# A change to a kernel

A Trainium2 kernel in Tile. Each change is traced through the code before it is run; then its result is given, and at the end why.

## The inputs

From the reference program:

~~~python
D_MODEL = 1024
BATCH = 1
SEQ = 256
DEPTH = 2
N_A_LAYERS = DEPTH // 2
N_B_LAYERS = DEPTH - N_A_LAYERS
MLSTM_HEADS = 4
MLSTM_INNER = 2 * D_MODEL
MLSTM_HEAD_DIM = MLSTM_INNER // MLSTM_HEADS
CONV_WIDTH = 4
MLSTM_CHUNK = 128
ATTN_HEADS = 16
ATTN_HEAD_DIM = D_MODEL // ATTN_HEADS
MOBA_BLOCK = 256
MOBA_TOPK = 3
MOBA_QCHUNK = 32
N_EXPERTS = 16
N_GROUPS = 4
EXPERTS_PER_GROUP = N_EXPERTS // N_GROUPS
MOE_TOPK = 2
D_FF_EXPERT = 512
MOE_ROW_BLOCK = 256
DEEPNORM_ALPHA = (2.0 * DEPTH) ** 0.25
DEEPNORM_BETA = (8.0 * DEPTH) ** -0.25
LN_EPS = 1e-5
N_MOD_PER_LAYER = 6
kernel_name = 'hybrid_mlstm_moba_groupmoe'
~~~

The reference program's inputs, by name, type and shape:

~~~text
x: float32 [1, 256, 1024]
c: float32 [1, 1024]
w_ada: float32 [1024, 14336]
b_ada: float32 [14336]
ln_g: float32 [2, 2, 1024]
ln_b: float32 [2, 2, 1024]
a_w_in: float32 [1, 1024, 4096]
a_conv_w: float32 [1, 4, 2048]
a_conv_b: float32 [1, 2048]
a_wq: float32 [1, 4, 512, 512]
a_wk: float32 [1, 4, 512, 512]
a_wv: float32 [1, 4, 512, 512]
a_w_if: float32 [1, 2048, 8]
a_b_if: float32 [1, 8]
a_gn_g: float32 [1, 2048]
a_skip: float32 [1, 2048]
a_w_out: float32 [1, 2048, 1024]
b_w_kv: float32 [1024, 2048]
b_wq: float32 [1, 1024, 1024]
b_wo: float32 [1, 1024, 1024]
moe_w_router: float32 [1024, 16]
moe_b_router: float32 [16]
moe_w_gate: float32 [2, 16, 1024, 512]
moe_w_up: float32 [2, 16, 1024, 512]
moe_w_down: float32 [2, 16, 512, 1024]
~~~

## The kernel

This version passes the check below. Parts that the changes do not touch are left out, as marked.

~~~python
from collections import deque
from contextlib import ExitStack
import numpy as np
import concourse.bass as bass
import concourse.tile as tile
from concourse import mybir
F32 = mybir.dt.float32
F32R = mybir.dt.float32r
BF16 = mybir.dt.bfloat16
I32 = mybir.dt.int32
AF = mybir.ActivationFunctionType
OP = mybir.AluOpType
AX = mybir.AxisListType
PSUM = bass.MemoryType.PSUM
P = 128
D = 1024
S = 256
NT = S // P
KD = D // P
DI = 2048
KI = DI // P
NH = 4
DH = DI // NH
AH = 16
E = 16
NG = 4
F = 512
SLOTS = 64
ALPHA = (2.0 * 2) ** 0.25
EPS = 1e-5
RING = 10
RING2 = 11
EXTRA = 4
RATE = (0.9, 1.2, 1.0)
ON_PE = (2, 4, 12, 6)
WA = 3
WB = 3
AHEAD = 100
FIRST = 300
POOL_LO = 1000
QZ = 3
LO_TAGS = ("yh", "yl", "aT", "shared")
SMALL = 1
FILL = 8, 2, 8
LEAD = 0, 0
PE_ORDER = 1, 0, 4, 3, 2
LAST = (0, 256), (256, 256), (512, 256), (768, 256)
PAST = 8
AT = 2, 6
BACC = dict(dynamic_dma_scratch_size=1024)
BIG = 1e30
def _columns(groups):
    at, span, o = {}, [], 0
    for g, names in enumerate(groups):
        o0 = o
        for n, w in names:
            at[n] = (g, o - o0, w)
            o += w
        span.append((o0, o - o0))
    return at, span, o
PC, PC_SPAN, NPC = _columns(((("c", KD), ("bada", 112), ("lng", 32), ("lnb", 32), ("wr", KD * E), ("br", E)),
                             (("cb", KI), ("gn", KI), ("skip", KI), ("cw", 4 * KI), ("wif", KI * 8), ("bif", 2))))
CS, CS_SPAN, NCS = _columns(((("ident", P), ("sel4", 1), ("iota", SLOTS), ("selr", E)),
                             (("hide", S), ("before", P), ("self", 12)), (("dist", 384),)))
def constants():
# ... lines 66 to 68 left out
    def put(name, v):
        g, o, w = CS[name]
        o += CS_SPAN[g][0]
        a[:, o:o + w] = v
# ... lines 73 to 78 left out
    put("iota", np.arange(SLOTS)[None, :])
    put("sel4", p % 32 == 0)
    m = np.zeros((P, 12))
    for g in range(4):
# ... lines 83 to 92 left out
class Blocks:
    def __init__(self, parts):
        self.parts = parts
    def __getitem__(self, key):
        p, k, n = key
        size = self.parts[0].shape[1]
        i, j = (k, k + 1) if isinstance(k, int) else (k.start, k.stop)
        assert (j - 1) // size == i // size
        return self.parts[i // size][p, i % size if isinstance(k, int) else slice(i % size, (j - 1) % size + 1), n]
def body(tc, **aps):
    with ExitStack() as ctx:
        _body(ctx, tc, **aps)
def _body(ctx, tc, x, w_ada, a_w_in, a_wq, a_wk, a_wv, a_w_out, b_w_kv, b_wq, b_wo, moe_w_gate, moe_w_up,
          moe_w_down, pc, rows, cst, out):
    nc = tc.nc
    V, A, G, T = nc.vector, nc.scalar, nc.gpsimd, nc.tensor
    keep = ctx.enter_context(tc.tile_pool(name="keep", bufs=1))
    small = ctx.enter_context(tc.tile_pool(name="small", bufs=2))
    ring = ctx.enter_context(tc.tile_pool(name="ring", bufs=RING * 2))
    psA = ctx.enter_context(tc.tile_pool(name="psA", bufs=4, space=PSUM))
    psB = ctx.enter_context(tc.tile_pool(name="psB", bufs=4, space=PSUM))
    def bankA(name):
        return psA.tile([P, 512], F32, tag="A", name=name)
    def bankB(name):
        return psB.tile([P, 512], F32, tag="B", name=name)
    cs = {0: keep.tile([P, CS_SPAN[0][1]], F32, name="cs")}
    pk = {0: keep.tile([P, PC_SPAN[0][1]], F32, name="pk")}
    xt = keep.tile([P, NT, D], F32, name="xt")
    rw = keep.tile([P, P], F32, name="rw")
    G.memset(rw, 0.0)
    nc.sync.dma_start(pk[0][:, 0:KD], pc[:, 0:KD])
    def load_x(q):
        nc.sync.dma_start(xt[:, :, 256 * q:256 * q + 256], x[:, 256 * q:256 * q + 256].rearrange("(t p) d -> p t d", p=P))
    def C(name):
        g, o, w = CS[name]
        return cs[g][:, o:o + w]
    def K(name):
        g, o, w = PC[name]
        return pk[g][:, o:o + w]
    def load_group(pool, tiles, spans, src, g, queue=A):
        o, w = spans[g]
        tiles[g] = pool.tile([P, w], F32, name=f"group{len(tiles)}_{w}")
        queue.dma_start(tiles[g], src[:, o:o + w])
    ident = C("ident")
    more, plan = deque(), deque()
    work = []
    count = [0]
    def piece(name, src):
        count[0] += 1
        src = src.rearrange("(k p) n -> p k n", p=P)
        _, k, n = src.shape
        m = min(1024 // n, k)
        parts = []
        for i in range(k // m):
            pool = ring
            if plan and plan[0]:
                pool = more[0]
                more.rotate(-1)
            plan.rotate(-1)
            parts.append(pool.tile([P, m, n], F32, tag="w", name=f"{name}_{i}"))
            nc.sync.dma_start(parts[i], src[:, m * i:m * i + m, :])
        return Blocks(parts)
    def more_rings(stack, n, name, lead, side=None):
        new = [stack.enter_context(tc.tile_pool(name=f"{name}{i}", bufs=1, side=side, reuse_waits="tile")) for i in range(n)]
        more.extendleft(new if side is None else new[::-1])
        make_plan(lead)
        def end():
            for p in new:
                more.remove(p)
            make_plan(0)
        stack.callback(end)
    def make_plan(lead):
        plan.clear()
        if more:
            lead = min(lead, len(more) - 1)
            n, m = 2 * RING + len(more) - lead, len(more) - lead
            plan.extend([1] * lead + [(i + 1) * m // n - i * m // n for i in range(n)])
    def room(name, n):
        return [ring.tile([P, 1024], F32, tag="w", name=f"{name}{i}") for i in range(n)]
    def cols(w, j, name):
        v = [piece(f"{name}_{i}", w[512 * i:512 * i + 512, 512 * j:512 * j + 512]) for i in range(2)]
        return lambda k: v[k // 4][:, k % 4:k % 4 + 2, :]
    turn = [0]
    def split(pool, src, name, dst=None):
        if dst is None:
            dst = pool.tile([P, 2, 2, 512], F32R, tag="whl", name=name)
        turn[0] += 1
        with tc.high_priority(AHEAD):
            A.copy(dst[:, 0], src)
            (G if turn[0] % POOL_LO == 0 else V).tensor_tensor(dst[:, 1], src, dst[:, 0].bitcast(F32), op=OP.subtract)
        return [(dst[:, 0, i, :], dst[:, 1, i, :]) for i in range(2)]
    def split_to(hi, lo, src):
        A.copy(hi, src)
        V.tensor_tensor(lo, src, hi.bitcast(F32), op=OP.subtract)
    def mm3(ps, l, r, start, stop):
        T.matmul(ps, l[0], r[0], start=start, stop=False, skip_group_check=True)
        T.matmul(ps, l[0], r[1], start=False, stop=False, skip_group_check=True)
        T.matmul(ps, l[1], r[0], start=False, stop=stop, skip_group_check=True)
    def dense_cm(pool, w, ks, act, banks, name, part=None):
        for i in range(0, len(ks), 2):
            if part is not None and i not in part:
                continue
            pump()
            ws = split(pool, w(ks[i]), f"{name}{ks[i]}")
            for z in range(2):
# ... lines 198 to 201 left out
                for c in range(4):
                    o = banks[c // 2][:, 256 * (c % 2):256 * (c % 2) + 256]
                    mm3(o, (hi[:, P * c:P * c + P], lo[:, P * c:P * c + P]), (h, l), i + z == 0 and c % 2 == 0, i + z == len(ks) - 1)
    def dense_tm(pool, w, ks, act, banks, name):
        for i in range(0, len(ks), 2):
            pump()
            ws = split(pool, w(ks[i]), f"{name}{ks[i]}")
            for z in range(2):
                if z:
                    pump()
                for t in range(NT):
                    mm3(banks[t], act(i + z, t), ws[z], i + z == 0, i + z == len(ks) - 1)
    mod = keep.tile([P, 14, KD], F32, name="mod")
    coef = keep.tile([P, 8, KD], F32, name="coef")
    csil = K("c")
    epsc = keep.tile([P, 1], F32, name="epsc")
    warm = keep.tile([P, 1], F32, name="warm")
    wr = keep.tile([P, KD * E + E], F32, name="wr")
    rb = keep.tile([P, 2 * E], F32, name="rb")
    G.memset(wr, 0.0)
    ones = keep.tile([P, 1], F32, name="ones")
# ... lines 223 to 227 left out
    before = keep.tile([P, P], BF16, name="before")
    onesq = keep.tile([P, 1], BF16, name="onesq")
    G.memset(onesq, 1.0)
    def shared(name):
        return keep.tile([P, 512], F32, tag="shared", name=name)
    def is_gate(j):
        return j < 12 and j % 3 == 2
    def ada_load(j, hf, i):
        return piece(f"ada{j}_{hf}_{i}", w_ada[512 * i:512 * i + 512, D * j + 512 * hf:D * j + 512 * hf + 512])
    def ada_sum(j, hf, red, accs):
        ps = bankB(f"adaps{j}_{hf}")
# ... lines 239 to 246 left out
        if not is_gate(j):
            mr = small.tile([P, 256], F32, tag="cv", name=f"mr{j}_{hf}")
# ... lines 249 to 258 left out
    def ada_columns(j, hf, mr):
        pt = bankB(f"adat{j}_{hf}")
        q = slice(64 * hf, 64 * hf + 64)
        for b in range(2):
            T.transpose(pt[:, 64 * b:64 * b + 64], mr[q, P * b:P * b + P], ident[q, q])
        k = 4 * hf
        V.tensor_tensor(mod[:, j, k:k + 4].rearrange("p (g b) -> p b g", b=2),
                        pt[:, 0:P].rearrange("p (b g z) -> p b g z", b=2, g=2)[:, :, :, 0],
                        K("bada")[:, 8 * j + k:8 * j + k + 4].rearrange("p (g b) -> p b g", b=2), op=OP.add)
    def ada_end(j, hf, red, accs, delay):
        mr = ada_sum(j, hf, red, accs)
        for _ in range(delay):
            yield 0
        if not is_gate(j):
            ada_columns(j, hf, mr)
    def ada_steps(j, hf, nacc=1, delay=8):
        acc = [work[0].tile([P, 512], F32, tag="adacc", name=f"adacc{j}_{hf}_{i}") for i in range(nacc)]
# ... lines 276 to 286 left out
        for _ in range(delay):
            yield 0
        yield from ada_end(j, hf, ones.to_broadcast([P, 32]), acc, delay // 4)
    def ada_pe(j, hf, delay=2):
        ps = bankB(f"adapp{j}_{hf}")
# ... lines 292 to 296 left out
        pr = work[0].tile([P, 512], F32, tag="adacc", name=f"adapr{j}_{hf}")
        A.copy(pr, ps)
        yield 8
        for _ in range(delay):
            yield 0
        yield from ada_end(j, hf, C("sel4").to_broadcast([P, 32]), [pr], delay)
    def run_all(g):
        for _ in g:
            pass
# ... lines 306 to 308 left out
    def step(g):
        try:
            return next(g)
        except StopIteration:
            return None
    def pump():
        for p in list(tail):
            if step(p[1]) is None:
                tail.remove(p)
        rate[1] = min(rate[1] + rate[0], 4.0)
        while todo and rate[1] >= 1:
            r = step(todo[0][1])
            if r:
                rate[1] -= r
            else:
                tail.append(todo.popleft())
    def ada_all(js=range(14)):
        for q in (tail, todo):
            for p in [p for p in q if p[0] in js]:
                run_all(p[1])
                q.remove(p)
    def queue(js, r):
        rate[0] = r
        todo.extend((j, (ada_pe if j in ON_PE else ada_steps)(j, hf)) for j in js for hf in range(2))
    def gate_rows(j):
        gt = keep.tile([P, D], F32, tag="gate", name=f"gate{j}")
        for h in range(2):
            pg = bankB(f"adag{j}_{h}")
            for g in range(2):
                q = 2 * h + g
                T.matmul(pg[:, 256 * g:256 * g + 256], ident[:, 32 * q:32 * q + 1].to_broadcast([P, P]), gaterow[j],
                         start=True, stop=True)
            A.activation(gt[:, 512 * h:512 * h + 512], pg, AF.Identity, bias=ones)
        return gt
    def coefs(i, ln, jsh, ks=slice(0, KD)):
        sc = coef[:, 2 * i, :]
        sh = coef[:, 2 * i + 1, :]
        V.tensor_scalar(sc[:, ks], mod[:, jsh + 1, ks], 1.0, None, op0=OP.add)
        if ln is None:
            V.tensor_copy(sh[:, ks], mod[:, jsh, ks])
        else:
            V.tensor_tensor(sh, sc, K("lnb")[:, 8 * ln:8 * ln + 8], op=OP.mult)
            V.tensor_tensor(sh, sh, mod[:, jsh, :], op=OP.add)
            V.tensor_tensor(sc, sc, K("lng")[:, 8 * ln:8 * ln + 8], op=OP.mult)
        return sc, sh
    def before_moe(layer):
        jm = 6 * layer + 3
        ada_all((jm - 1, jm, jm + 1))
        gate = gate_rows(jm - 1)
        sc, sh = coefs(1, 2 * layer, jm)
        wk = K("wr").rearrange("p (k e) -> p k e", e=E)
        t = small.tile([P, 2, KD, E], F32, tag="cv", name=f"wrt{layer}")
        for z, m in enumerate((sc, sh)):
            V.tensor_tensor(t[:, z], wk, m.unsqueeze(2).to_broadcast([P, KD, E]), op=OP.mult)
        ps = bankB(f"rb{layer}")
        T.matmul(ps[:, 0:2 * KD * E], ones.to_broadcast([P, P]), t.rearrange("p z k e -> p (z k e)"), start=True, stop=True)
        V.tensor_reduce(rb.rearrange("p (z e) -> p z e", z=2), ps[:, 0:2 * KD * E].rearrange("p (z k e) -> p z e k", z=2, k=KD),
                        axis=AX.X, op=OP.add)
        V.scalar_tensor_tensor(wr[:, 0:KD * E].rearrange("p (k e) -> p k e", e=E), rb[:, 0:E].unsqueeze(1).to_broadcast([P, KD, E]),
                               -1.0 / D, t[:, 0], op0=OP.mult, op1=OP.add)
        return gate
    def ln_rows(ln, t, scale):
        for q in range(2):
            for h in range(2):
                A.activation(t[q][:, 512 * h:512 * h + 512], ln_bank(ln, q, h, bankB), AF.Copy, scale=scale)
        return t
    def ln_bank(ln, q, h, bank):
        pg = bank(f"lnps{ln}_{q}_{h}")
        for z in range(4):
            r = 32 * q + 8 * ln + 4 * h + z
            T.matmul(pg[:, P * z:P * z + P], ident[:, r:r + 1].to_broadcast([P, P]), rw, start=True, stop=True)
        return pg
    def transposed(src, name, k2):
        pt = bankB(f"{name}{k2}")
        for kk in range(2):
            k = 2 * k2 + kk
            for t in range(NT):
                T.transpose(pt[:, 256 * kk + P * t:256 * kk + P * t + P], src[:, t, P * k:P * k + P], ident)
        return pt
    def modulated(src, emit, name):
        for k2 in range(KD // 2):
            pt = transposed(src, name, k2)
            for kk in range(2):
                emit(2 * k2 + kk, pt[:, 256 * kk:256 * kk + 256], k2 % 2)
    def affine(dst, ps, sc, sh, k, odd):
        if odd:
            V.tensor_scalar(dst, ps, sc[:, k:k + 1], sh[:, k:k + 1], op0=OP.mult, op1=OP.add)
        else:
            A.activation(dst, ps, AF.Identity, bias=sh[:, k:k + 1], scale=sc[:, k:k + 1])
    def affine_split(hi, lo, sc, sh, nm):
        def emit(k, ps, odd):
            t = small.tile([P, S], F32, tag="cv", name=f"{nm}{k}")
            affine(t, ps, sc, sh, k, odd)
            split_to(hi[:, k, :], lo[:, k, :], t)
        return emit
    def preload(func):
        ins = A.activation(warm, epsc, func)
        tc.keep_in_program_order(ins)
        return ins.ins
    def rstd_of(dst, var):
        A.activation(dst, var, AF.Sqrt, bias=epsc)
        V.reciprocal(dst, dst)
    def add_gated(t, o, n, y, gate, name, dst=xt):
        c = slice(o, o + n)
        tmp = small.tile([P, 512], F32, tag="lntmp", name=f"lntmp{name}{t}{o}")[:, 0:n]
        V.tensor_tensor(tmp, y, gate[:, c], op=OP.mult)
        V.tensor_tensor(dst[:, t, c], dst[:, t, c], tmp, op=OP.add)
    def ln_stats(src, t, name):
        st = small.tile([P, 4, 6], F32, tag="lnst", name=f"lnst{name}{t}")
        mv = small.tile([P, 2], F32, tag="lnmv", name=f"lnmv{name}{t}")
        rs = small.tile([P, 1], F32, tag="lnrs", name=f"lnrs{name}{t}")
        for i in range(4):
            V.bn_stats(st[:, i, :], src[:, t, 256 * i:256 * i + 256])
        V.bn_aggr(mv, st)
        rstd_of(rs, mv[:, 1:2])
        return mv[:, 0:1], rs
    def normalise(src, t, st, on_act=False):
        if on_act:
            nb = small.tile([P, 1], F32, tag="lnnb", name=f"lnnb{count[0]}_{t}")
            V.scalar_tensor_tensor(nb, st[0], -1.0, st[1], op0=OP.mult, op1=OP.mult)
            return A.activation(xt[:, t, :], src[:, t, :], AF.Identity, bias=nb, scale=st[1])
        return V.tensor_scalar(xt[:, t, :], src[:, t, :], st[0], st[1], op0=OP.subtract, op1=OP.mult)
    def ln_affine(row):
        for t in range(NT):
            G.tensor_tensor(xt[:, t, :], xt[:, t, :], row[0], op=OP.mult)
            G.tensor_tensor(xt[:, t, :], xt[:, t, :], row[1], op=OP.add)
    actx = ExitStack()
    wsp = actx.enter_context(tc.tile_pool(name="wsp", bufs=WA))
    work.append(actx.enter_context(tc.tile_pool(name="worka", bufs=2)))
    pa = actx.enter_context(tc.tile_pool(name="pa", bufs=1))
    pe = actx.enter_context(tc.tile_pool(name="pe", bufs=1))
    ph = pe.tile([P, KD, S], F32R, tag="hh", name="hh")
    xc, vall = {}, {}
    for n in PE_ORDER:
        if n == 4:
            pl_ = pe.tile([P, KD, S], F32R, name="hl")
        else:
            xc[n] = pe.tile([P, 4, S], F32, tag=f"xc{n}", name=f"xc{n}")
            vall[n] = pe.tile([P, NT, DH], F32, tag=f"v{n}", name=f"v{n}")
    ptx = ExitStack()
    pt1 = ptx.enter_context(tc.tile_pool(name="pt", bufs=1, side="right"))
    sT = pe.tile([P, NH, 384], F32, name="sT")
    wif = pe.tile([P, KI, 32], F32, name="wif")
# ... lines 452 to 455 left out
    def xm_dense(h, w, banks, part):
        dense_cm(wsp, w, range(KD), hact, banks, f"win{h}_", part)
    sc, sh = coef[:, 0, :], mod[:, 0, :]
    def stay_warm(n, name):
        ps = bankB(f"warm{name}")
        for _ in range(n):
            tc.keep_in_program_order(T.matmul(ps, onesq.to_broadcast([P, P]), onesq.to_broadcast([P, 512]), start=True, stop=True))
    stay_warm(FILL[0], 0)
    def start_ada(q):
        ps = bankB(f"adas{q}")
        pt = bankB(f"adat{q}")
        for m in (1, 0):
            w = piece(f"ada{m}_{q}", w_ada[:, D * m + 256 * q:D * m + 256 * q + 256])
            for k in range(KD):
                g = 32 * (k % 4)
                T.matmul(ps[g:g + 32, 256 * m:256 * m + 256], csil[:, k:k + 1].to_broadcast([P, 32]), w[:, k, :],
                         start=(k < 4), stop=(k >= 4), skip_group_check=True)
                if q == 0 and k % 4 == 3:
                    stay_warm(FILL[1], f"{m}{k}")
            if m and q == 0:
                nc.sync.dma_start(cs[0][:, 0:P + 1], cst[:, 0:P + 1])
                load_x(0)
                nc.sync.dma_start(pk[0][:, KD:], pc[:, KD:PC_SPAN[0][1]])
            elif m:
                load_x(q)
            with tc.high_priority(FIRST):
                start_mod(q, m, ps, pt)
        tx = transposed(xt, "tx", q)
        emit = affine_split(ph, pl_, sc, sh, "aff0_")
        if q == 0:
            stay_warm(FILL[2], "x")
        with tc.high_priority(FIRST):
            for kk in range(2):
                emit(2 * q + kk, tx[:, 256 * kk:256 * kk + 256], kk)
    def start_mod(q, m, ps, pt):
        pr = small.tile([P, S], F32, tag="cv", name=f"adapr{q}_{m}")
        A.copy(pr, ps[:, S * m:S * m + S])
        for b in range(2):
            T.matmul(pt[:, 2 * m + b:2 * m + b + 1], pr[:, P * b:P * b + P], C("sel4"), start=True, stop=True)
        k = slice(2 * q, 2 * q + 2)
        if m:
            V.scalar_tensor_tensor(sc[:, k], pt[:, 2:4], 1.0, K("bada")[:, KD + 2 * q:KD + 2 * q + 2], op0=OP.add, op1=OP.add)
        else:
            V.tensor_tensor(sh[:, k], pt[:, 0:2], K("bada")[:, k], op=OP.add)
    def start_loads(q):
        for h in range(3):
            win[h, 2 * q] = piece(f"win{h}_{q}", a_w_in[256 * q:256 * q + 256, 512 * h:512 * h + 512])[:, 0:2, :]
        if q == 1:
            load_group(pa, pk, PC_SPAN, pc, 1, nc.sync)
            G.tensor_copy(wif[:, :, 0:8], K("wif").rearrange("p (k j) -> p k j", j=8))
            nc.sync.dma_start(cs[0][:, P + 1:], cst[:, P + 1:CS_SPAN[0][1]])
            load_group(pa, cs, CS_SPAN, cst, 1, nc.sync)
            nc.sync.dma_start(rw[0:96, :], rows)
            G.tensor_copy(before, C("before"))
    def start_dense(q, hs=range(3)):
        for h in hs:
            xm_dense(h, lambda k: win[h, k], banks[h], range(2 * q, 2 * q + 2))
    start_ada(0)
    start_loads(0)
    for q in range(1, 4):
        start_ada(q)
        start_loads(q)
        start_dense(q - 1)
    for t in range(NT):
        G.tensor_scalar(xt[:, t, :], xt[:, t, :], ALPHA, 0.0, op0=OP.mult, op1=OP.add)
    def xm_part(h, banks=None):
        if banks is None:
            banks = [bankA(f"xm{h}_{i}") for i in range(2)]
            xm_dense(h, cols(a_w_in, h, f"win{h}"), banks, None)
        xm = pt1.tile([P, 4, 3 + S], F32, tag="xm", name=f"xm{h}")
        G.memset(xm[:, :, 0:3], 0.0)
        for i in range(2):
            A.copy(xm[:, 2 * i:2 * i + 2, 3:3 + S], banks[i].rearrange("p (a b) -> p a b", a=2))
        mh = pt1.tile([P, 4, S], F32R, tag="mh", name=f"mh{h}")
        ml = pt1.tile([P, 4, S], F32R, tag="ml", name=f"ml{h}")
        split_to(mh, ml, xm[:, :, 3:3 + S])
        cw = K("cw").rearrange("p (j k) -> p j k", j=4)
        cv = pa.tile([P, 4, S], F32, tag="q", name=f"cv{h}")
        for j in range(4):
            for c in range(4):
                n = 4 * h + c
                if j == 0:
                    A.activation(cv[:, c, :], xm[:, c, 0:S], AF.Identity, bias=K("cb")[:, n:n + 1], scale=cw[:, 0, n:n + 1])
                else:
                    V.scalar_tensor_tensor(cv[:, c, :], xm[:, c, j:j + S], cw[:, j, n:n + 1], cv[:, c, :], op0=OP.mult, op1=OP.add)
        A.activation(xc[h], cv, AF.Silu)
        ch = pa.tile([P, 4, S], F32R, tag="ch", name=f"ch{h}")
        cl = pt1.tile([P, 4, S], F32R, tag="cl", name=f"cl{h}")
        split_to(ch, cl, xc[h])
        return mh, ml, ch, cl
    def qkv_part(h, parts):
        mh, ml, ch, cl = parts
        wv, wq, wk = [(lambda v: lambda k: v[:, k:k + 2, :])(piece(f"w{n}{h}", w[h])) for n, w in (("v", a_wv), ("q", a_wq), ("k", a_wk))]
        banks = [bankA(f"v{h}_{t}") for t in range(NT)]
        dense_tm(wsp, wv, range(4), lambda k, t: (mh[:, k, P * t:P * t + P], ml[:, k, P * t:P * t + P]), banks, f"wv{h}_")
        for t in range(NT):
            A.copy(vall[h][:, t, :], banks[t])
        qT = pa.tile([P, 4, S], F32, tag="q", name=f"qT{h}")
        kT = pa.tile([P, 4, S], F32, tag="k", name=f"kT{h}")
        for nm, w, dst in (("q", wq, qT), ("k", wk, kT)):
            banks = [bankA(f"{nm}{h}_{i}") for i in range(2)]
            dense_cm(wsp, w, range(4), lambda k: (ch[:, k, :], cl[:, k, :]), banks, f"w{nm}{h}_")
            for i in range(2):
                pv = banks[i].rearrange("p (a b) -> p a b", a=2)
                A.copy(dst[:, 2 * i:2 * i + 2, :], pv)
        ps = bankB(f"sps{h}")
        for k in range(4):
# ... lines 563 to 566 left out
    def gates_part():
# ... lines 568 to 571 left out
        sif = pa.tile([P, S], F32, name="sif")
        V.tensor_copy(sif, pif[:, 0:S])
        pg2 = bankB("pgates")
        T.matmul(pg2[0:NH, 0:S], C("self")[:, 0:4], sif, start=True, stop=True)
        T.matmul(pg2[0:NH, S:2 * S], C("self")[:, 4:8], sif, start=True, stop=True)
        r1 = [small.tile([NH, 2, S], F32, tag="lntmp", name=f"grow{i}") for i in range(2)]
        gi, gf, ge, gu = [r1[i // 2][:, i % 2, :] for i in range(4)]
        gl, gd = [small.tile([NH, S], F32, tag="cv", name=f"growa{i}") for i in range(2)]
# ... lines 580 to 585 left out
        V.tensor_scalar(gu, ge, 1.0, None, op0=OP.add)
        A.activation(gl, gu, AF.Ln)
        V.tensor_scalar(gd, gu, -1.0, None, op0=OP.add)
        V.tensor_tensor(gd, ge, gd, op=OP.subtract)
        V.reciprocal(gu, gu)
        V.tensor_tensor(gd, gd, gu, op=OP.mult)
        V.tensor_tensor(gl, gl, gd, op=OP.add)
        V.scalar_tensor_tensor(gf, gf, 0.0, gl, op0=OP.min, op1=OP.subtract)
        G.memset(gz, 0.0)
        V.tensor_tensor_scan(gb, gf, gz, 0.0, op0=OP.add, op1=OP.add)
        V.tensor_tensor(gg, gi, gb, op=OP.subtract)
        gM = pa.tile([P, S], F32, name="gM")
# ... lines 598 to 600 left out
        A.activation(gm, gm, AF.Exp, scale=-1.0)
# ... lines 602 to 605 left out
        gcol = pa.tile([P, NT, 8], F32, name="gcol")
        V.tensor_copy(gcol, pcol[:, 0:16].rearrange("p (t j) -> p t j", t=2))
        return gM, gcol
    def decay_part(h, gM, gcol):
        hide = C("hide")
        pm = bankB(f"pm{h}")
        T.matmul(pm[:, 0:S], ident[:, h:h + 1].to_broadcast([P, P]), gM, start=True, stop=True)
        arg = small.tile([P, 384], F32, tag="lntmp", name=f"arg{h}")
        V.scalar_tensor_tensor(arg[:, 0:S], pm[:, 0:S], gcol[:, 0, h:h + 1], hide, op0=OP.subtract, op1=OP.max)
        V.scalar_tensor_tensor(arg[:, S:384], pm[:, P:S], gcol[:, 1, h:h + 1], hide[:, 0:P], op0=OP.subtract, op1=OP.max)
        A.activation(arg, arg, AF.Exp, scale=-1.0)
        V.tensor_tensor(sT[:, h, :], sT[:, h, :], arg, op=OP.mult)
    start_dense(3, range(1))
    parts = xm_part(0, banks[0])
    start_dense(3, range(1, 3))
    queue((2, 3, 4, 5, 12, 13, 6, 7), RATE[0])
    for h in range(1, NH):
        nxt = xm_part(h, banks[h] if h < 3 else None)
        qkv_part(h - 1, parts)
        parts = nxt
# ... lines 626 to 630 left out
    def z_dense(h, part):
        if h not in zs:
            zs[h] = cols(a_w_in, 4 + h, f"wz{h}"), [(bankA if h < 2 else bankB)(f"z{h}_{i}") for i in range(2)]
        dense_cm(wsp, zs[h][0], range(KD), hact, zs[h][1], f"wz{h}_", part)
    def z_out(h):
        sz = pa.tile([P, 4, S], F32, tag=("q", "k")[h % 2], name=f"sz{h}")
        for i in range(2):
            A.activation(sz[:, 2 * i:2 * i + 2, :], zs[h][1][i].rearrange("p (a b) -> p a b", a=2), AF.Silu)
        return sz
    def z_part(h):
        z_dense(h, range(KD))
        return z_out(h)
# ... lines 643 to 647 left out
    for h in range(NH):
        T.matmul(pd[32 * h:32 * h + 32, 0:S], ones.to_broadcast([P, 32]), sT[:, h, 0:S], start=True, stop=False)
        T.matmul(pd[32 * h:32 * h + 32, P:S], ones.to_broadcast([P, 32]), sT[:, h, S:384], start=False, stop=True)
    dr = small.tile([P, S], F32, tag="cv", name="denrow")
    A.copy(dr, pd[:, 0:S])
    pdt = bankB("pdt")
    for t in range(NT):
        T.transpose(pdt[:, P * t:P * t + P], dr[:, P * t:P * t + P], ident)
    den = pa.tile([P, NT, NH], F32, name="den")
    pdv = pdt[:, 0:S].rearrange("p (t h z) -> p t h z", t=NT, h=NH)[:, :, :, 0]
    V.scalar_tensor_tensor(den, pdv, -1.0, gcol[:, :, 4:8], op0=OP.mult, op1=OP.max)
    V.tensor_tensor(den, den, pdv, op=OP.max)
    V.reciprocal(den, den)
    den2 = pa.tile([P, NT, NH], F32, name="den2")
    V.tensor_tensor(den2, den, den, op=OP.mult)
    def num_part(h):
        nums = []
        for t in range(NT):
            pn = bankB(f"num{h}_{t}")
            src = [(0, sT[:, h, P * t:P * t + P])] + ([(1, sT[:, h, S:384])] if t else [])
            for i, (s_, l) in enumerate(src):
                T.matmul(pn, l, vall[h][:, s_, :], start=(i == 0), stop=(i == len(src) - 1))
            nums.append(pn)
        mv = small.tile([P, NT, 2], F32, tag="gnmv", name=f"gnmv{h}")
        for t in range(NT):
            st = small.tile([P, 6], F32, tag="gnst", name=f"gnst{h}_{t}")
            V.bn_stats(st, nums[t])
            V.bn_aggr(mv[:, t, :], st)
        sg = small.tile([P, NT], F32, tag="sg", name=f"sg{h}")
# ... lines 677 to 679 left out
        hn = pa.tile([P, NT, DH], F32, tag="ch", name=f"hn{h}")
        nb = small.tile([P, NT], F32, tag="gnnb", name=f"gnnb{h}")
# ... lines 682 to 685 left out
    def act_part(h, hn):
        hl = []
        def room_for():
            for n in ("v", "xc"):
                hl.append(pe.tile([P, 4, S], F32R, tag=f"{n}{h % 2}", name=f"a{n}{h}"))
        def split_half(c2):
            c = slice(2 * c2, 2 * c2 + 2)
            split_to(hl[0][:, c, :], hl[1][:, c, :], sz[h][:, c, :])
        if h >= 2:
            room_for()
        for c2 in range(2):
# ... lines 697 to 701 left out
            for c in range(2):
                n = 4 * h + 2 * c2 + c
                u = small.tile([P, S], F32, tag="cv", name=f"u{n}")
# ... lines 705 to 715 left out
    def wout_load(h):
        return [piece(f"wout{h}_{hf}", a_w_out[512 * h:512 * h + 512, 512 * hf:512 * hf + 512]) for hf in range(2)]
    def wout_part(h, w, ahl):
        ws = {}
        late = pe.tile([P, 2, 2, 512], F32R, tag="hh", name="wlate") if h == 3 else None
        for hf in range(2):
            for k in range(0, 4, 2):
                pump()
                pump()
                ws[k, hf], ws[k + 1, hf] = split(wsp, w[hf][:, k:k + 2, :], f"wo{h}_{k}{hf}", late if (k, hf) == (0, 0) else None)
            if h < 3:
                for t in range(NT):
# ... lines 728 to 750 left out
    def moe(layer, y, gate1, last):
        ln0 = 2 * layer
        jm = 6 * layer + 3
        with ExitStack() as mc:
            pm = mc.enter_context(tc.tile_pool(name=f"pm{layer}", bufs=1, reuse_waits="tile"))
            p2 = mc.enter_context(tc.tile_pool(name=f"pmd{layer}", bufs=2, reuse_waits="tile"))
# ... lines 757 to 759 left out
            xT = pm.tile([P, NT, KD, P], F32, tag="xe", name=f"xT{layer}")
            xh = pm.tile([P, NT, D], F32R, tag="acc", name=f"xh{layer}")
            xl = {(t, h): (keep if n == "shared" else pm).tile([P, 512], F32R, tag=n, name=f"xl{layer}_{t}{h}")
                  for (t, h), n in zip(((0, 0), (0, 1), (1, 0), (1, 1)), LO_TAGS)}
            lg = pm.tile([P, NT, E], F32, name=f"lg{layer}")
            for t in range(NT):
# ... lines 766 to 776 left out
                lr = small.tile([P, P], F32, tag="cv", name=f"lr{layer}_{t}")
# ... lines 778 to 784 left out
            def split_x(t):
                with tc.issue_after(end):
                    A.copy(xh[:, t, :], xt[:, t, :])
                for h in range(2):
                    c = slice(512 * h, 512 * h + 512)
                    G.tensor_tensor(xl[t, h], xt[:, t, c], xh[:, t, c].bitcast(F32), op=OP.subtract)
            split_x(0)
            def sm(nm, shape, dt=F32):
                return pm.tile([P] + shape, dt, name=f"{nm}_{layer}")
            def bc(t, n):
                return t.unsqueeze(len(t.shape)).to_broadcast(list(t.shape) + [n])
# ... lines 796 to 808 left out
            def losses(dst, s):
                for d, ge, lt in ((1, 0, 1), (2, 2, 2), (3, 1, 0)):
                    V.tensor_tensor(dst[:, :, d:4, ge], s[:, :, 0:4 - d], s[:, :, d:4], op=OP.is_ge)
                    V.tensor_tensor(dst[:, :, 0:4 - d, lt], s[:, :, 0:4 - d], s[:, :, d:4], op=OP.is_lt)
# ... lines 813 to 839 left out
            W = sm("W", [NT, E])
# ... lines 841 to 846 left out
            def onehot(q):
                oh = ohs[q] = pm.tile([P, NT, 4, SLOTS], F32R, tag="oh", name=f"onehot{layer}_{q}")
                for t in range(NT):
                    V.tensor_tensor(oh[:, t], bc(pos[:, t, 4 * q:4 * q + 4], SLOTS),
                                    C("iota").unsqueeze(1).to_broadcast([P, 4, SLOTS]), op=OP.is_equal)
# ... lines 852 to 860 left out
            def slots(t, e, n):
                return ohs[e // 4][:, t, e % 4:e % 4 + n, :].rearrange("p e s -> p (e s)")
            def gather(q):
                xe = pm.tile([P, KD, 256], F32, tag="xe", name=f"xe{layer}_{q}")
                for k2 in range(KD // 2):
                    if q:
                        hi = pm.tile([P, NT, S], F32R, tag=("yh", "aT")[k2 % 2], name=f"ghi{layer}_{q}{k2}")
                        lo = (small if k2 % 2 else pm).tile([P, NT, S], F32R, tag=("yl", "lntmp")[k2 % 2], name=f"glo{layer}_{q}{k2}")
# ... lines 869 to 886 left out
            def slots_T(b):
                pt = bankB(f"oT{layer}_{b}")
                for t in range(NT):
                    T.transpose(pt[:, P * t:P * t + P], slots(t, 2 * b, 2).bitcast(F32), ident)
                for t in range(NT):
                    T.matmul(pt[:, 256:256 + E], slots(t, 2 * b, 2).bitcast(F32), W[:, t, :], start=(t == 0), stop=(t == NT - 1))
                ohT[b] = p2.tile([P, S], F32R, tag="ohT", name=f"ohT{layer}_{b}")
                V.tensor_copy(ohT[b], pt[:, 0:S])
                for z in range(2):
                    V.tensor_copy(wsl[64 * z:64 * z + 64, b:b + 1], pt[64 * z:64 * z + 64, 256 + 2 * b + z:257 + 2 * b + z])
            def chunks(b):
                return ((0, 512), (512, 512)) if b < E // 2 - SMALL else LAST
# ... lines 899 to 905 left out
            def load(b, part, ahead=0):
                n = max(i for i, (c, p, _) in enumerate(order) if (c, p) == (b, part)) + 1 + ahead
                for c, p, i in order[len(ws):n]:
                    e, z = 2 * c + i % 2, i // 2
                    if p < 2:
                        src = (moe_w_gate, moe_w_up)[p][layer, e, 512 * z:512 * z + 512, :]
                    else:
                        o, w = chunks(c)[z]
                        src = moe_w_down[layer, e, :, o:o + w]
                    ws[c, p, i] = piece(f"w{layer}_{c}_{p}{i}", src)
            def gate_up(b, xe, p, name, between=None, bank=bankA):
                ps = bank(f"{name}{layer}_{b}")
                for k in range(KD):
                    if between and k == KD // 2:
                        between()
                    for z in range(2):
                        T.matmul(ps[64 * z:64 * z + 64, :], xe[:, k, P * (b % 2) + 64 * z:P * (b % 2) + 64 * z + 64],
                                 ws[b, p, 2 * (k // 4) + z][:, k % 4, :], start=(k == 0), stop=(k == KD - 1))
                return ps
            def gated(b, pg):
                a = shared(f"a{layer}_{b}")
                A.activation(a, pg, AF.Silu)
                return a
            def up_part(b, xe, a):
                pu = gate_up(b, xe, 1, "pu")
                V.tensor_tensor(a, a, pu, op=OP.mult)
            def transposed_a(b, a, tag="aT"):
                pt = bankB(f"aT{layer}_{b}")
                for k in range(4):
                    T.transpose(pt[:, P * k:P * k + P], a[:, P * k:P * k + P], ident)
                aT = pm.tile([P, 4, P], F32, tag=tag, name=f"aT{layer}_{b}")
                A.copy(aT, pt.rearrange("p (k s) -> p k s", k=4))
                return aT
            def down(b, h, py, aT):
                for k in range(4):
                    for z in range(2):
                        T.matmul(py[64 * z:64 * z + 64, :], aT[:, k, 64 * z:64 * z + 64], ws[b, 2, 2 * h + z][:, k, :],
                                 start=(k == 0), stop=(k == 3))
            def combine(b, h, y):
                o, w = chunks(b)[h]
                for t in range(NT):
                    po = bankB(f"po{layer}_{b}_{t}{h}")[:, 0:w]
                    oh = ohT[b][:, P * t:P * t + P]
                    if b == last_b:
                        T.matmul(po, oh.bitcast(F32), y, start=True, stop=True)
                        V.tensor_tensor(acc[:, t, o:o + w], acc[:, t, o:o + w], po, op=OP.add)
                    else:
                        for i in range(2):
                            T.matmul(po, oh, y[i], start=i == 0, stop=i == 1)
                        add_gated(t, o, w, po, gate, f"e{layer}_{b}_", acc)
            def outputs(b, h, py):
                o, w = chunks(b)[h]
                if b == last_b:
                    if not yg:
                        yg.append(pm.tile([P, D], F32, tag="xe", name=f"yg{layer}"))
                    y = yg[0][:, o:o + w]
                    V.scalar_tensor_tensor(y, py, wsl[:, b:b + 1], gate[:, o:o + w], op0=OP.mult, op1=OP.mult)
                    return y
                yh, yl = [pm.tile([P, w], F32R, tag=n, name=f"{n}{layer}_{b}_{h}") for n in ("yh", "yl")]
                A.activation(yh, py, AF.Copy, scale=wsl[:, b:b + 1])
                V.scalar_tensor_tensor(yl, py, wsl[:, b:b + 1], yh.bitcast(F32), op0=OP.mult, op1=OP.subtract)
                return yh, yl
            yg = []
            def down_part(*pairs):
                held = None
                for b, aT in pairs:
                    for h, (o, w) in enumerate(chunks(b)):
                        py = bankA(f"py{layer}_{b}_{h}")[:, 0:w]
                        down(b, h, py, aT)
                        if held:
                            combine(*held)
                        held = b, h, outputs(b, h, py)
                combine(*held)
            def overflow():
                with tc.tile_pool(name=f"ov{layer}", bufs=1) as po_:
# ... lines 981 to 984 left out
                    def next_w():
                        turn[0] += 1
                        return wts[turn[0] % 4]
# ... lines 988 to 994 left out
                    cnt = po_.tile([P, 1], F32, name=f"ocnt{layer}")
                    V.memset(cnt, 0.0)
                    with tc.For_i(0, E, 1) as e:
                        sel = po_.tile([P, E], F32, name=f"osel{layer}")
                        wc = po_.tile([P, NT], F32, name=f"owc{layer}")
                        V.tensor_scalar(sel, C("iota")[:, 0:E], cnt, None, op0=OP.is_equal)
                        V.tensor_scalar(cnt, cnt, 1.0, None, op0=OP.add)
                        for t in range(NT):
                            s2 = po_.tile([P, E], F32, name=f"os2{layer}_{t}")
                            V.tensor_tensor(s2, W2[:, t, :], sel, op=OP.mult)
                            V.tensor_reduce(wc[:, t:t + 1], s2, axis=AX.X, op=OP.add)
                        for t in range(NT):
# ... lines 1007 to 1021 left out
                            for h in range(2):
# ... lines 1023 to 1029 left out
                                tmp = small.tile([P, 512], F32, tag="lntmp", name=f"oy{layer}_{t}{h}")
# ... lines 1031 to 1036 left out
            acc = pm.tile([P, NT, D], F32, tag="acc", name=f"acc{layer}")
# ... lines 1038 to 1043 left out
            def rest():
                n = nc.values_load(mxi[0:1, 0:1], min_val=0, max_val=S)
                with tc.If(n > SLOTS):
                    overflow()
# ... lines 1048 to 1085 left out
    wsp = bctx.enter_context(tc.tile_pool(name="wspb", bufs=WB, reuse_waits="tile"))
    pbh = bctx.enter_context(tc.tile_pool(name="pbh", bufs=1, reuse_waits="tile"))
    pb3 = bctx.enter_context(tc.tile_pool(name="pb3", bufs=3, reuse_waits="tile"))
    work[0] = bctx.enter_context(tc.tile_pool(name="workb", bufs=2, reuse_waits="tile"))
    pb = bctx.enter_context(tc.tile_pool(name="pb", bufs=1, reuse_waits="tile"))
    qh = pb.tile([P, KD, S], F32R, name="qh")
    ql = pb.tile([P, KD, S], F32R, name="ql")
    kh = pb.tile([P, KD, S], F32R, name="kh")
    kl = pb.tile([P, KD, S], F32R, name="kl")
# ... lines 1095 to 1097 left out
    kT = pbh.tile([P, KD, S], F32, tag="kT", name="bkT")
    vv = pbh.tile([P, NT, D], F32, tag="vv", name="bv")
    qzs = [pb.tile([P, 2, 2, S], F32, name=f"qz{i}") for i in range(QZ)]
# ... lines 1101 to 1105 left out
    def k_part(i):
        w = cols(b_w_kv, i, f"wk_{i}")
        banks = [bankA(f"bk{i}_{c}") for c in range(2)]
        dense_cm(wsp, w, range(KD), lambda k: (kh[:, k, :], kl[:, k, :]), banks, f"bk{i}_")
        for c in range(2):
            A.copy(kT[:, 4 * i + 2 * c:4 * i + 2 * c + 2, :], banks[c].rearrange("p (a b) -> p a b", a=2))
    def v_part(i):
        w = cols(b_w_kv, 2 + i, f"wv_{i}")
        banks = [bankA(f"bv{i}_{t}") for t in range(NT)]
        dense_tm(wsp, w, range(KD), lambda k, t: (kh[:, k, P * t:P * t + P], kl[:, k, P * t:P * t + P]), banks, f"bv{i}_")
        for t in range(NT):
            A.copy(vv[:, t, 512 * i:512 * i + 512], banks[t])
    def q_part(i):
        w = cols(b_wq, i, f"wq_{i}")
        banks = [bankA(f"bq{i}_{c}") for c in range(2)]
        dense_cm(wsp, w, range(KD), lambda k: (qh[:, k, :], ql[:, k, :]), banks, f"bq{i}_")
        for c2 in range(2):
            pv = banks[c2].rearrange("p (a b) -> p a b", a=2)
            qz = qzs[(2 * i + c2) % QZ]
            V.tensor_scalar(qz[0:64, 0], pv[0:64], 0.125, None, op0=OP.mult)
            V.tensor_scalar(qz[64:128, 1], pv[64:128], 0.125, None, op0=OP.mult)
    def scores(e):
        qz = qzs[(e // 2) % QZ]
        sb = pb3.tile([P, 2, 384], F32, tag="sb", name=f"sb{e}")
# ... lines 1130 to 1135 left out
        mx = small.tile([P, NT, 2], F32, tag="mx", name=f"mx{e}")
        sm_ = small.tile([P, NT, 2], F32, tag="smx", name=f"smx{e}")
# ... lines 1138 to 1146 left out
    def attend(e, sb):
        po = bankA(f"bo{e}")
        for par in range(2):
# ... lines 1150 to 1153 left out
            pT = work[0].tile([P, 384], F32, tag="pT", name=f"bpT{h}")
# ... lines 1155 to 1163 left out
    lnrow = pbh.tile([P, 2, D], F32, tag="oh", name="lnrow")
    ln_affine(ln_rows(1, [lnrow[:, q, :] for q in range(2)], ALPHA))
    oh_ = pbh.tile([P, KD, S], F32R, tag="oh", name="oh_")
    ol_ = pbh.tile([P, KD, S], F32R, name="ol_")
# ... lines 1168 to 1191 left out
    def wo_mm(t, hf, k, wp):
        mm3(yB[t][hf], (oh_[:, k, P * t:P * t + P], ol_[:, k, P * t:P * t + P]), wp, k == 0, k == KD - 1)
# ... lines 1194 to 1201 left out
    late = [pbh.tile([P, 2, 2, 512], F32R, tag=n, name=f"{n}_wo") for n in ("kT", "vv")]
# ... lines 1203 to 1215 left out
_BIG = ['x', 'w_ada', 'a_w_in', 'a_wq', 'a_wk', 'a_wv', 'a_w_out', 'b_w_kv', 'b_wq', 'b_wo', 'moe_w_gate', 'moe_w_up',
        'moe_w_down']
_OUT = (S, D)
# ... lines 1219 to 1235 left out
def kernel(**inputs):
# ... lines 1237 to 1241 left out
    for n, a in arr.items():
        feeds[f"in_{n}_dram"] = a
        args[n] = nc.dram_tensor(f"in_{n}_dram", a.shape, mybir.dt.from_np(a.dtype), kind="ExternalInput").ap()
    args["out"] = nc.dram_tensor("out_0_dram", _OUT, F32, kind="ExternalOutput").ap()
# ... lines 1246 to 1250 left out
~~~

## The check

Each version is built for the chip and then run in the instruction-level simulator with its race detector on. The run must end, and the outputs must be finite and agree with the reference within bounds. A version can fail by a data race, a semaphore race, a deadlock, NaN or inf, wrong values, a read of memory that it has not written, or a refusal by the build. The simulator fills memory that was never written with NaN and refuses most reads of bytes that still belong to an earlier tile. Tile gives a tile its slot at its first write; tiles of one tag take their slots in the order in which the code first writes them, while other ready work may be reordered; a deadlock over slots is found when the kernel is built.

## Change 1, to the kernel above

~~~diff
--- before.py
+++ after.py
@@ -1,5 +1,6 @@
 from collections import deque
 from contextlib import ExitStack
+from types import SimpleNamespace
 import numpy as np
 import concourse.bass as bass
 import concourse.tile as tile
@@ -41,6 +42,9 @@
 QZ = 3
 LO_TAGS = ("yh", "yl", "aT", "shared")
 SMALL = 1
+PIN = True
+START = dict(p=(1, "P"), P=(0, "P"), v=(1, "V"), V=(0, "V"), g=(1, "G"), G=(0, "G"))
+SEQ = "vdd1xPd0", "vdd1xPd0", "vdd1xPd0"
 FILL = 8, 2, 8
 LEAD = 0, 0
 PE_ORDER = 1, 0, 4, 3, 2
@@ -105,7 +109,14 @@
 def _body(ctx, tc, x, w_ada, a_w_in, a_wq, a_wk, a_wv, a_w_out, b_w_kv, b_wq, b_wo, moe_w_gate, moe_w_up,
           moe_w_down, pc, rows, cst, out):
     nc = tc.nc
-    V, A, G, T = nc.vector, nc.scalar, nc.gpsimd, nc.tensor
+    V, A, G = nc.vector, nc.scalar, nc.gpsimd
+    pinned = [False]
+    def ordered(f):
+        def g(*a, **kw):
+            ins = f(*a, **kw)
+            return tc.keep_in_program_order(ins) if pinned[0] else ins
+        return g
+    T = SimpleNamespace(matmul=ordered(nc.tensor.matmul), transpose=ordered(nc.tensor.transpose))
     keep = ctx.enter_context(tc.tile_pool(name="keep", bufs=1))
     small = ctx.enter_context(tc.tile_pool(name="small", bufs=2))
     ring = ctx.enter_context(tc.tile_pool(name="ring", bufs=RING * 2))
@@ -461,42 +472,59 @@
         for _ in range(n):
             tc.keep_in_program_order(T.matmul(ps, onesq.to_broadcast([P, P]), onesq.to_broadcast([P, 512]), start=True, stop=True))
     stay_warm(FILL[0], 0)
-    def start_ada(q):
-        ps = bankB(f"adas{q}")
-        pt = bankB(f"adat{q}")
+    def start_ada_load(q):
         for m in (1, 0):
-            w = piece(f"ada{m}_{q}", w_ada[:, D * m + 256 * q:D * m + 256 * q + 256])
-            for k in range(KD):
-                g = 32 * (k % 4)
-                T.matmul(ps[g:g + 32, 256 * m:256 * m + 256], csil[:, k:k + 1].to_broadcast([P, 32]), w[:, k, :],
-                         start=(k < 4), stop=(k >= 4), skip_group_check=True)
-                if q == 0 and k % 4 == 3:
-                    stay_warm(FILL[1], f"{m}{k}")
+            wada[m, q] = piece(f"ada{m}_{q}", w_ada[:, D * m + 256 * q:D * m + 256 * q + 256])
             if m and q == 0:
                 nc.sync.dma_start(cs[0][:, 0:P + 1], cst[:, 0:P + 1])
                 load_x(0)
                 nc.sync.dma_start(pk[0][:, KD:], pc[:, KD:PC_SPAN[0][1]])
             elif m:
                 load_x(q)
+    def start_sum(q, m, eng):
+        w = wada[m, q]
+        if eng == "P":
+            ps = bankB(f"adas{m}_{q}")
+            acc = [work[0].tile([P, 256], F32, tag="adacc", name=f"adacs{m}_{q}")]
+            for k in range(KD):
+                g = 32 * (k % 4)
+                T.matmul(ps[g:g + 32, 0:256], csil[:, k:k + 1].to_broadcast([P, 32]), w[:, k, :],
+                         start=(k < 4), stop=(k >= 4), skip_group_check=True)
+                if q == 0 and k % 4 == 3:
+                    stay_warm(FILL[1], f"{m}{k}")
             with tc.high_priority(FIRST):
-                start_mod(q, m, ps, pt)
-        tx = transposed(xt, "tx", q)
+                A.copy(acc[0], ps[:, 0:256])
+        else:
+            e = V if eng == "V" else G
+            two = work[0].tile([P, 2, 256], F32, tag="adacc", name=f"adacs{m}_{q}")
+            acc = [two[:, 0], two[:, 1]]
+            with tc.high_priority(FIRST):
+                for k in range(KD):
+                    a, c = acc[k % 2], csil[:, k:k + 1]
+                    if k < 2:
+                        e.tensor_scalar(a, w[:, k, :], c, 0.0, op0=OP.mult, op1=OP.add)
+                    else:
+                        e.scalar_tensor_tensor(a, w[:, k, :], c, a, op0=OP.mult, op1=OP.add)
+        sums[m, q] = acc, C("sel4") if eng == "P" else ones
+    def start_mod(q, m):
+        acc, red = sums[m, q]
+        pt = bankB(f"adat{m}_{q}")
+        with tc.high_priority(FIRST):
+            for b in range(2):
+                for i, a in enumerate(acc):
+                    T.matmul(pt[:, b:b + 1], a[:, P * b:P * b + P], red, start=(i == 0), stop=(i == len(acc) - 1))
+            k = slice(2 * q, 2 * q + 2)
+            if m:
+                V.scalar_tensor_tensor(sc[:, k], pt[:, 0:2], 1.0, K("bada")[:, KD + 2 * q:KD + 2 * q + 2], op0=OP.add, op1=OP.add)
+            else:
+                V.tensor_tensor(sh[:, k], pt[:, 0:2], K("bada")[:, k], op=OP.add)
+    def start_emit(q, tx):
         emit = affine_split(ph, pl_, sc, sh, "aff0_")
         if q == 0:
             stay_warm(FILL[2], "x")
         with tc.high_priority(FIRST):
             for kk in range(2):
                 emit(2 * q + kk, tx[:, 256 * kk:256 * kk + 256], kk)
-    def start_mod(q, m, ps, pt):
-        pr = small.tile([P, S], F32, tag="cv", name=f"adapr{q}_{m}")
-        A.copy(pr, ps[:, S * m:S * m + S])
-        for b in range(2):
-            T.matmul(pt[:, 2 * m + b:2 * m + b + 1], pr[:, P * b:P * b + P], C("sel4"), start=True, stop=True)
-        k = slice(2 * q, 2 * q + 2)
-        if m:
-            V.scalar_tensor_tensor(sc[:, k], pt[:, 2:4], 1.0, K("bada")[:, KD + 2 * q:KD + 2 * q + 2], op0=OP.add, op1=OP.add)
-        else:
-            V.tensor_tensor(sh[:, k], pt[:, 0:2], K("bada")[:, k], op=OP.add)
     def start_loads(q):
         for h in range(3):
             win[h, 2 * q] = piece(f"win{h}_{q}", a_w_in[256 * q:256 * q + 256, 512 * h:512 * h + 512])[:, 0:2, :]
@@ -510,12 +538,34 @@
     def start_dense(q, hs=range(3)):
         for h in hs:
             xm_dense(h, lambda k: win[h, k], banks[h], range(2 * q, 2 * q + 2))
-    start_ada(0)
+            yield
+    wada, sums = {}, {}
+    start_ada_load(0)
     start_loads(0)
+    pinned[0] = PIN
+    for m in (1, 0):
+        start_sum(0, m, "P")
+        start_mod(0, m)
+    start_emit(0, transposed(xt, "tx", 0))
     for q in range(1, 4):
-        start_ada(q)
+        start_ada_load(q)
         start_loads(q)
-        start_dense(q - 1)
+        dense = start_dense(q - 1)
+        for i, op in enumerate(SEQ[q - 1]):
+            if op == "d":
+                next(dense)
+            elif op == "x":
+                tx = transposed(xt, "tx", q)
+            elif op in "01":
+                start_mod(q, int(op))
+                if op == "0":
+                    start_emit(q, tx)
+            else:
+                m, eng = START[op]
+                start_sum(q, m, eng)
+        for _ in dense:
+            pass
+    pinned[0] = False
     for t in range(NT):
         G.tensor_scalar(xt[:, t, :], xt[:, t, :], ALPHA, 0.0, op0=OP.mult, op1=OP.add)
     def xm_part(h, banks=None):
@@ -615,9 +665,11 @@
         V.scalar_tensor_tensor(arg[:, S:384], pm[:, P:S], gcol[:, 1, h:h + 1], hide[:, 0:P], op0=OP.subtract, op1=OP.max)
         A.activation(arg, arg, AF.Exp, scale=-1.0)
         V.tensor_tensor(sT[:, h, :], sT[:, h, :], arg, op=OP.mult)
-    start_dense(3, range(1))
+    for _ in start_dense(3, range(1)):
+        pass
     parts = xm_part(0, banks[0])
-    start_dense(3, range(1, 3))
+    for _ in start_dense(3, range(1, 3)):
+        pass
     queue((2, 3, 4, 5, 12, 13, 6, 7), RATE[0])
     for h in range(1, NH):
         nxt = xm_part(h, banks[h] if h < 3 else None)
~~~

### Trace

1. The hunks in order.
- Import of `SimpleNamespace`: no memory.
- `PIN`, `START`, `SEQ`: `v` is (m=1, VectorE), `P` is (m=0, TensorE); `g` and `G` occur in no `SEQ` string.
- `T` becomes a wrapper: while `pinned[0]` holds, every matmul and transpose passes through `tc.keep_in_program_order`.
- `start_ada` splits into `start_ada_load` (ring tag "w", `xt`, `cs`, `pk`), `start_sum` (bank `adas`, new tiles of `work[0]` tag "adacc"), `start_mod` (bank `adat`, columns 0:2, writes `sc`, `sh`) and `start_emit` (tag "cv", `ph`, `pl_`). The "cv" tile `adapr` goes.
- `start_dense` becomes a generator; a new driver loop.
- Two later calls drain the generator.

2. Loads and the ring. `piece` for `w_ada` sees [128, 8, 256], so `m = 4` and two parts per piece. For `a_w_in` it sees [128, 2, 512], one part. One q takes 4 + 3 = 7 slots of 20. The DMA order on `nc.sync` is as before: ada1, x, ada0, then `start_loads`. Trips 0 and 1 hold tiles 1 to 14. Trip 2 holds tiles 15 to 21, and tile 21 needs one release: `ada1_0` is freed by trip 0's matmuls, which depend on no later load. Trip 3 needs 8 releases in total. Trip 0's seven tiles and `ada1_1` are all read by the end of trip 1. No cycle forms over tag "w".

3. Are `ident`, `sel4` and `bada` loaded before their reads? `start_ada_load(0)` issues `cs[0][:, 0:P + 1]` and `pk[0][:, KD:]` ahead of every sum. `ident` is columns 0:128 and `sel4` column 128, both inside that DMA. `csil = K("c")` was loaded at the top. Closed by those two `dma_start` lines.

4. The "P" sum. Matmul k writes `ps[g:g + 32, 0:256]` with g = 0, 32, 64, 96 for k = 0..3 under `start=True`, then again for k = 4..7 under `start=False`. The Trainium skill, "PSUM — Partial Sum Buffer", says a first matmul clears the bits only on the quadrants it writes, so the four groups leave each other alone. All 128 partitions are written before `A.copy(acc[0], ps[:, 0:256])`. `start_mod` contracts over partitions with `sel4`, which is 1 at p = 0, 32, 64, 96, and so adds the four partial sums. Output `pt[:, b]` is [128, 1].

5. The "V" sum, q=1, m=1. `two` is [128, 2, 256] fp32, 2048 bytes per partition, the size of the existing [P, 512] "adacc" tiles, so the tag does not grow. k=0 writes `two[:, 0] = w0*c0 + 0`, and k=1 writes `two[:, 1]`. k=2..7 read `a` only after that write and compute `w_k*c_k + a`. `w[:, k, :]` with an int k gives [128, 256] from part k // 4. All operands are SBUF, start at partition 0, and have one fp32 pointer scalar: legal on VectorE. The branch on GpSimd is never traced. The reducer is `ones`, which sums all 128 partitions of both halves: the sum over p and k of c[p,k]·w[p,k,n], the same total as step 4. The lines after `ones = keep.tile([P, 1], ...)` are left out; its printed uses (`ones.to_broadcast([P, 32])` as reducer, `bias=ones`) read it as 1.0, and it is declared long before this point.

6. Two groups in bank `pt`: can the start of b=1 spoil b=0? The order written is (b0,i0,start), (b0,i1), (b1,i0,start), (b1,i1), all on 128 partitions of one bank. A start of b1 between b0's two matmuls would make b0's second overwrite its partial sum. The loop finishes b0 first, `pinned[0]` is True on these calls, and the Trainium skill, "TensorE: Matmul & The Clock Gate", states that matmuls start and end in program order. The later start clears bits and leaves column 0's data. `pt[:, 0:2]` is fully written before the VectorE read. Up to `pinned[0] = False`, the same pin also holds the matmuls of `dense_cm` in written order.

7. The driver, "vdd1xPd0". The ops are sum(m=1), two `next(dense)`, `start_mod(q, 1)`, transposes, sum(m=0), a third `next`, `start_mod(q, 0)` and the emit. The generator yields three times for `range(3)`, so the third `next` returns normally. `op in "01"` is false for `v` and `P`. `sums[1, q]` and `sums[0, q]` exist before their mods, and `tx` before `start_emit`. `start_dense(q - 1)` reads `ph[:, 2q-2:2q]`, emitted on the previous trip, through `hact` (left out), and `win[h, 2q-2]`, loaded then. Trip 3 emits k = 6, 7 before `start_dense(3, ...)`, and both later calls are drained. `sc[:, k]` and `sh[:, k]` are written before `affine` reads them.

8. Slots of "adacc" (bufs=2). First writes: adacs1_0, adacs0_0, then per q the V tile and the P tile. adacs1_1 needs adacs1_0, freed by `start_mod(0, 1)`. adacs0_1 needs a slot while adacs1_1 was already read by mod 1 earlier on TensorE. adacs1_2 needs adacs1_1 or adacs0_1, both read on trip 1. Each releasing matmul precedes, in pinned order, every matmul that waits on the new tile.

9. Slots of tag "B" (bufs=4) under the pin. Trip 0: adas1_0 lives while warm13 and warm17 come and go; then adat1_0; then adas0_0 with warm03 and warm07, adat0_0, tx0, warmx. Warm banks have no reader and free after their matmuls. The first writes of warm03 and warm07 need adas1_0 and warm13 or adat1_0 released, which rest on `A.copy`, the V op of `start_mod(0, 1)` and earlier matmuls. warmx comes while tx0 is held for the emit, with at most adat0_0 besides. Trip q: adat1, tx, adas0, adat0, four tiles at most; adat0 is the fourth and needs only the previous trip's tiles gone. tx of trip q-1 is freed by the emit that this trip's dense matmuls already await. How `banks[h]` divides its six banks over A and B is left out. If two of them sit in B, only two slots remain, so that case is run as well. adat1 frees after its V op, before tx and adas0 hold both slots. adat0 then needs adas0, freed by `A.copy`, which waits only on earlier matmuls. On trip 0, adas plus one warm bank fit, each warm bank freeing before the next. No step needs three live tiles, where the old code held `ps`, `pt` and `tx`.

10. The rest of the pin. `stay_warm` now applies `keep_in_program_order` twice to one matmul. The call returns an instruction only by the wrapper's use of it, and the Trainium skill does not say what a repeated call does; a second identical order adds no cycle in the printed lines. `pump()` finds `todo` empty until `queue(...)`. The ScalarE copy and the emit run at priority 300, above `split` at 100; a split waiting for a "whl" slot waits on dense matmuls whose inputs come from trip q-1 alone. The removed `adapr` takes with it only waits on "cv" slots. Cross-engine ordering, `G.tensor_scalar(xt...)` after the transposes included, follows from tracked tile accesses.

11. Weighing. No fault follows from the printed lines. The riskiest new access is the two-matmul group per column of `pt`, closed by the b-outer loop under `pinned[0] = PIN`. Next come a slot cycle under pinned order, which steps 8 and 9 do not find, and a builder objection to the doubled pin. The changed summation order moves results by fp32 rounding only. The version is expected to pass.

Verdict before the run: it passes the check (chance of passing: 77 in 100).

### Result

The version passed the check.

## Why change 1 passed

A near version read memory that it had not written, or went out of bounds:

~~~text
RuntimeError: Attempt to read data for sbuf tensor mod_76 (id: 10) accessed memory that's uninitialized
~~~

From that version to this one:

~~~diff
--- before.py
+++ after.py
@@ -519,6 +519,5 @@
             else:
                 V.tensor_tensor(sh[:, k], pt[:, 0:2], K("bada")[:, k], op=OP.add)
-    def start_emit(q):
-        tx = transposed(xt, "tx", q)
+    def start_emit(q, tx):
         emit = affine_split(ph, pl_, sc, sh, "aff0_")
         if q == 0:
@@ -548,5 +547,5 @@
         start_sum(0, m, "P")
         start_mod(0, m)
-    start_emit(0)
+    start_emit(0, transposed(xt, "tx", 0))
     for q in range(1, 4):
         start_ada_load(q)
@@ -557,7 +556,9 @@
                 next(dense)
             elif op == "x":
-                start_emit(q)
+                tx = transposed(xt, "tx", q)
             elif op in "01":
                 start_mod(q, int(op))
+                if op == "0":
+                    start_emit(q, tx)
             else:
                 m, eng = START[op]
~~~

The most fragile place is the order of the letters in `"vdd1xPd0"`. The emit reads `sc[:, k:k + 1]` and `sh[:, k:k + 1]` in `affine`, and `sh` is `mod[:, 0, :]`. For trip q its columns 2q and 2q+1 are written only by `V.tensor_tensor(sh[:, k], pt[:, 0:2], K("bada")[:, k], op=OP.add)` in `start_mod(q, 0)`, the last letter of the string.

In the near version `x` called `start_emit(q)` whole. On trip 1 the order was `v d d 1 x`, so the emit for k = 2, 3 stood in the code before `P` and `0`. Column 2 and 3 of `sc` had been written at `1`; those of `sh` had not. A read is ordered after writes that precede it in the code, so nothing held it back. The message names the tensor, `mod_76`, and not the instruction; the reader is likely the `bias=sh[:, k:k + 1]` of k = 2. Trip 0 was safe in both versions: both mods run before its emit.

The passing version keeps only `tx = transposed(xt, "tx", q)` at `x` and emits under `if op == "0": start_emit(q, tx)`, after the write. The deciding rule, write before read in program order, comes from the code and the message. On a chip the near version would likely use stale bias values (not run).

The trace in hindsight. The forecast was right. Step 7 decided it: it walked the string and found `sc[:, k]` and `sh[:, k]` written before `affine`, though it did not quote `if op == "0"`. Step 11 ranked the `pt` groups above this.

Step 8 holds. Unsupported in step 10: "priority 300, above `split` at 100" is a guess, since the meaning of `high_priority`'s argument is not printed. Step 9 treats two of the six `banks[h]` in B as only a possibility, but the six are live together and `psA` has four slots, so the two-slot case is the one that counts once all six are written. No count is false.

Left-out lines: step 5 (value of `ones`), step 7 (`hact`), step 9 (`banks[h]`). The pass settles the doubled `keep_in_program_order` and the slot cycles at the build, and `ones` in the simulator.

To carry over. When a change drives a function's parts from a sequence string, expand the string for the first loop trip and check that each slice a step reads, such as a bias column, is written before it in the code, by an earlier letter or ahead of the string.
